# Rework of the last expert's step in the MoE loop: down-bias matmuls in four row groups, hidden transposes in another PSUM bank, and the look-ahead gather only when another sweep follows

A Trainium2 kernel in raw Bass, reviewed for correctness before it was run.

## The reference

~~~python
import math
import jax, jax.numpy as jnp
from jax import lax
import numpy as np
D_MODEL = 1024
BATCH = 1
SEQ = 256
DEPTH = 1
MEM_LEN = 256
DIFF_HEADS = 4
DIFF_HEAD_DIM = 64
DIFF_WIDTH = DIFF_HEADS * 2 * DIFF_HEAD_DIM
MOBA_HEADS = 8
MOBA_HEAD_DIM = 64
MOBA_WIDTH = MOBA_HEADS * MOBA_HEAD_DIM
MIX_WIDTH = DIFF_WIDTH + MOBA_WIDTH
MOBA_BLOCK = 256
MOBA_TOPK = 3
Q_BLOCK = 128
ROPE_THETA = 500000.0
ROT_DIM = 64 // 4
MEM_HEADS = 4
MEM_HEAD_DIM = D_MODEL // MEM_HEADS
N_EXPERTS = 32
TOP_K = 4
D_FF = D_MODEL
SWIGLU_ALPHA = 1.702
SWIGLU_LIMIT = 7.0
LN_EPS = 1e-5
RMS_EPS = 1e-5
DEEPNORM_ALPHA = (2.0 * DEPTH) ** 0.25
DEEPNORM_BETA = (8.0 * DEPTH) ** -0.25
kernel_name = "hybrid_diffattn_moba_memxattn_moe_deepnorm"
def layer_norm(x, g, b):
    xf = x.astype(jnp.float32)
    mu = jnp.mean(xf, axis=-1, keepdims=True)
    var = jnp.mean(jnp.square(xf - mu), axis=-1, keepdims=True)
    return ((xf - mu) * lax.rsqrt(var + LN_EPS) * g + b).astype(x.dtype)
def rms_norm(x, g):
    xf = x.astype(jnp.float32)
    return (xf * lax.rsqrt(jnp.mean(xf * xf, axis=-1, keepdims=True) + RMS_EPS) * g).astype(x.dtype)
def rope_tables(seq):
    inv_freq = ROPE_THETA ** (-jnp.arange(0, ROT_DIM, 2, dtype=jnp.float32) / ROT_DIM)
    ang = jnp.arange(seq, dtype=jnp.float32)[:, None] * inv_freq[None, :]
    return jnp.cos(ang), jnp.sin(ang)
def apply_partial_rope(x, cos, sin):
    half = cos.shape[-1]
    bshape = (cos.shape[0],) + (1,) * (x.ndim - 3) + (half,)
    c = cos.reshape(bshape).astype(x.dtype)
    s = sin.reshape(bshape).astype(x.dtype)
    x1, x2, rest = x[..., :half], x[..., half:2 * half], x[..., 2 * half:]
    return jnp.concatenate([x1 * c - x2 * s, x2 * c + x1 * s, rest], axis=-1)
def differential_attention(q, k, v, lam, lambda_init, subln_g):
    B, S = q.shape[0], q.shape[1]
    nqb = S // Q_BLOCK
    scale = DIFF_HEAD_DIM ** -0.5
    q_blocks = q.reshape(B, nqb, Q_BLOCK, DIFF_HEADS, 2, DIFF_HEAD_DIM).swapaxes(0, 1)
    kpos = jnp.arange(S)
    def one_block(args):
        qi, i = args
        qpos = i * Q_BLOCK + jnp.arange(Q_BLOCK)
        s = jnp.einsum('bqhcd,bkhcd->bhcqk', qi, k).astype(jnp.float32) * scale
        s = jnp.where(kpos[None, :] <= qpos[:, None], s, -jnp.inf)
        p = jax.nn.softmax(s, axis=-1)
        a = p[:, :, 0] - lam * p[:, :, 1]
        return jnp.einsum('bhqk,bkhe->bqhe', a.astype(v.dtype), v)
    o = lax.map(one_block, (q_blocks, jnp.arange(nqb)))
    o = o.swapaxes(0, 1).reshape(B, S, DIFF_HEADS, 2 * DIFF_HEAD_DIM)
    o = rms_norm(o, subln_g) * (1.0 - lambda_init)
    return o.reshape(B, S, DIFF_WIDTH)
def moba_attention(q, k, v):
    B, S, H, d = q.shape
    scale = d ** -0.5
    s_pad = -(-S // MOBA_BLOCK) * MOBA_BLOCK
    nb = s_pad // MOBA_BLOCK
    n_sel = min(MOBA_TOPK, nb)
    pad = ((0, 0), (0, s_pad - S), (0, 0), (0, 0))
    kb = jnp.pad(k, pad).reshape(B, nb, MOBA_BLOCK, H, d).transpose(0, 3, 1, 2, 4)
    vb = jnp.pad(v, pad).reshape(B, nb, MOBA_BLOCK, H, d).transpose(0, 3, 1, 2, 4)
    k_mean = jnp.mean(kb.astype(jnp.float32), axis=3)
    qh = q.transpose(0, 2, 1, 3)
    gate = jnp.einsum('bhsd,bhnd->bhsn', qh.astype(jnp.float32), k_mean)
    fully_past = jnp.arange(nb)[None, :] < (jnp.arange(S) // MOBA_BLOCK)[:, None]
    gate = jnp.where(fully_past, gate, -jnp.inf)
    _, sel = lax.top_k(gate, n_sel)
    n_chunks = S // Q_BLOCK
    def per_batch(args):
        q_b, kb_b, vb_b, sel_b = args
        def per_chunk(c):
            q0 = c * Q_BLOCK
            qc = lax.dynamic_slice_in_dim(q_b, q0, Q_BLOCK, axis=1)
            sc = lax.dynamic_slice_in_dim(sel_b, q0, Q_BLOCK, axis=1)
            qpos = q0 + jnp.arange(Q_BLOCK)
            own_blk = q0 // MOBA_BLOCK
            k_sel = jax.vmap(lambda kbh, sh: kbh[sh])(kb_b, sc)
            v_sel = jax.vmap(lambda vbh, sh: vbh[sh])(vb_b, sc)
            s_sel = jnp.einsum('hqd,hqnld->hqnl', qc, k_sel).astype(jnp.float32) * scale
            slot_valid = jnp.arange(n_sel) < own_blk
            s_sel = jnp.where(slot_valid[None, None, :, None], s_sel, -jnp.inf)
            k_own = lax.dynamic_index_in_dim(kb_b, own_blk, axis=1, keepdims=False)
            v_own = lax.dynamic_index_in_dim(vb_b, own_blk, axis=1, keepdims=False)
            s_own = jnp.einsum('hqd,hld->hql', qc, k_own).astype(jnp.float32) * scale
            kpos_own = own_blk * MOBA_BLOCK + jnp.arange(MOBA_BLOCK)
            s_own = jnp.where(kpos_own[None, None, :] <= qpos[None, :, None], s_own, -jnp.inf)
            s_all = jnp.concatenate([s_sel.reshape(H, Q_BLOCK, n_sel * MOBA_BLOCK), s_own], axis=-1)
            p = jax.nn.softmax(s_all, axis=-1).astype(v_b_dtype)
            p_sel = p[..., :n_sel * MOBA_BLOCK].reshape(H, Q_BLOCK, n_sel, MOBA_BLOCK)
            p_own = p[..., n_sel * MOBA_BLOCK:]
            return (jnp.einsum('hqnl,hqnld->hqd', p_sel, v_sel)
                    + jnp.einsum('hql,hld->hqd', p_own, v_own))
        o = lax.map(per_chunk, jnp.arange(n_chunks))
        return o.transpose(1, 0, 2, 3).reshape(H, S, d)
    v_b_dtype = v.dtype
    o = lax.map(per_batch, (qh, kb, vb, sel))
    return o.transpose(0, 2, 1, 3).reshape(B, S, MOBA_WIDTH)
def hybrid_mixer(h, w_in, lq1, lk1, lq2, lk2, subln_g, w_out, lambda_init, cos, sin):
    B, S, _ = h.shape
    proj = h @ w_in
    cuts = [DIFF_WIDTH, 2 * DIFF_WIDTH, 3 * DIFF_WIDTH,
            3 * DIFF_WIDTH + MOBA_WIDTH, 3 * DIFF_WIDTH + 2 * MOBA_WIDTH]
    dq, dk, dv, mq, mk, mv = jnp.split(proj, cuts, axis=-1)
    dq = apply_partial_rope(dq.reshape(B, S, DIFF_HEADS, 2, DIFF_HEAD_DIM), cos, sin)
    dk = apply_partial_rope(dk.reshape(B, S, DIFF_HEADS, 2, DIFF_HEAD_DIM), cos, sin)
    dv = dv.reshape(B, S, DIFF_HEADS, 2 * DIFF_HEAD_DIM)
    lam = (jnp.exp(jnp.sum(lq1.astype(jnp.float32) * lk1.astype(jnp.float32)))
           - jnp.exp(jnp.sum(lq2.astype(jnp.float32) * lk2.astype(jnp.float32))) + lambda_init)
    out_a = differential_attention(dq, dk, dv, lam, lambda_init, subln_g)
    mq = apply_partial_rope(mq.reshape(B, S, MOBA_HEADS, MOBA_HEAD_DIM), cos, sin)
    mk = apply_partial_rope(mk.reshape(B, S, MOBA_HEADS, MOBA_HEAD_DIM), cos, sin)
    mv = mv.reshape(B, S, MOBA_HEADS, MOBA_HEAD_DIM)
    out_b = moba_attention(mq, mk, mv)
    return jnp.concatenate([out_a, out_b], axis=-1) @ w_out
def memory_cross_attention(h, mem_n, w_q, w_kv, w_o):
    B, S, D = h.shape
    M = mem_n.shape[1]
    q = (h @ w_q).reshape(B, S, MEM_HEADS, MEM_HEAD_DIM)
    k, v = jnp.split(mem_n @ w_kv, 2, axis=-1)
    k = k.reshape(B, M, MEM_HEADS, MEM_HEAD_DIM)
    v = v.reshape(B, M, MEM_HEADS, MEM_HEAD_DIM)
    s = jnp.einsum('bshd,bmhd->bhsm', q, k).astype(jnp.float32) * (MEM_HEAD_DIM ** -0.5)
    p = jax.nn.softmax(s, axis=-1).astype(v.dtype)
    o = jnp.einsum('bhsm,bmhd->bshd', p, v).reshape(B, S, D)
    return o @ w_o
def clamped_swiglu(hidden):
    glu, lin = hidden[..., ::2], hidden[..., 1::2]
    glu = jnp.minimum(glu, SWIGLU_LIMIT)
    lin = jnp.clip(lin, -SWIGLU_LIMIT, SWIGLU_LIMIT)
    return glu * jax.nn.sigmoid(SWIGLU_ALPHA * glu) * (lin + 1.0)
def moe_ffn(h, w_router, b_router, w_mlp1, b_mlp1, w_mlp2, b_mlp2):
    B, S, D = h.shape
    xt = h.reshape(B * S, D)
    logits = (xt @ w_router + b_router).astype(jnp.float32)
    top_val, top_idx = lax.top_k(logits, TOP_K)
    top_w = jax.nn.softmax(top_val, axis=-1)
    combine = jnp.einsum('tk,tke->te', top_w,
                         jax.nn.one_hot(top_idx, N_EXPERTS, dtype=jnp.float32)).astype(h.dtype)
    y = jnp.zeros_like(xt)
    for e in range(N_EXPERTS):
        hid = clamped_swiglu(xt @ w_mlp1[e] + b_mlp1[e])
        y = y + combine[:, e:e + 1] * (hid @ w_mlp2[e] + b_mlp2[e])
    return y.reshape(B, S, D)
def setup_inputs(seed: int = 0) -> dict:
    key = jax.random.key(seed)
    ks = jax.random.split(key, 30)
    f32 = jnp.float32
    L, D = DEPTH, D_MODEL
    def nrm(k, shape, scale):
        return jax.random.normal(k, shape, f32) * scale
    x = nrm(ks[0], (BATCH, SEQ, D), 1.0)
    mem = nrm(ks[1], (BATCH, MEM_LEN, D), 1.0)
    w_in = jnp.concatenate([
        nrm(ks[2], (L, D, 2 * DIFF_WIDTH), D ** -0.5),
        nrm(ks[3], (L, D, DIFF_WIDTH), D ** -0.5 * DEEPNORM_BETA),
        nrm(ks[4], (L, D, 2 * MOBA_WIDTH), D ** -0.5),
        nrm(ks[5], (L, D, MOBA_WIDTH), D ** -0.5 * DEEPNORM_BETA)], axis=-1)
    diff_lambda_q1 = nrm(ks[6], (L, DIFF_HEAD_DIM), 0.1)
    diff_lambda_k1 = nrm(ks[7], (L, DIFF_HEAD_DIM), 0.1)
    diff_lambda_q2 = nrm(ks[8], (L, DIFF_HEAD_DIM), 0.1)
    diff_lambda_k2 = nrm(ks[9], (L, DIFF_HEAD_DIM), 0.1)
    diff_subln_g = 1.0 + nrm(ks[10], (L, 2 * DIFF_HEAD_DIM), 0.05)
    w_mix_out = nrm(ks[11], (L, MIX_WIDTH, D), MIX_WIDTH ** -0.5 * DEEPNORM_BETA)
    ln1_g = 1.0 + nrm(ks[12], (L, D), 0.05)
    ln1_b = nrm(ks[13], (L, D), 0.02)
    mem_ln_g = 1.0 + nrm(ks[14], (D,), 0.05)
    mem_ln_b = nrm(ks[15], (D,), 0.02)
    w_mem_q = nrm(ks[16], (L, D, D), D ** -0.5)
    w_mem_kv = jnp.concatenate([nrm(ks[17], (L, D, D), D ** -0.5),
                                nrm(ks[18], (L, D, D), D ** -0.5 * DEEPNORM_BETA)], axis=-1)
    w_mem_o = nrm(ks[19], (L, D, D), D ** -0.5 * DEEPNORM_BETA)
    ln2_g = 1.0 + nrm(ks[20], (L, D), 0.05)
    ln2_b = nrm(ks[21], (L, D), 0.02)
    w_router = nrm(ks[22], (L, D, N_EXPERTS), D ** -0.5)
    b_router = nrm(ks[23], (L, N_EXPERTS), 0.01)
    w_mlp1 = nrm(ks[24], (L, N_EXPERTS, D, 2 * D_FF), D ** -0.5)
    b_mlp1 = nrm(ks[25], (L, N_EXPERTS, 2 * D_FF), 0.01)
    w_mlp2 = nrm(ks[26], (L, N_EXPERTS, D_FF, D), D_FF ** -0.5 * DEEPNORM_BETA)
    b_mlp2 = nrm(ks[27], (L, N_EXPERTS, D), 0.01)
    ln3_g = 1.0 + nrm(ks[28], (L, D), 0.05)
    ln3_b = nrm(ks[29], (L, D), 0.02)
    return {"x": x, "mem": mem, "w_in": w_in,
            "diff_lambda_q1": diff_lambda_q1, "diff_lambda_k1": diff_lambda_k1,
            "diff_lambda_q2": diff_lambda_q2, "diff_lambda_k2": diff_lambda_k2,
            "diff_subln_g": diff_subln_g, "w_mix_out": w_mix_out, "ln1_g": ln1_g, "ln1_b": ln1_b,
            "mem_ln_g": mem_ln_g, "mem_ln_b": mem_ln_b, "w_mem_q": w_mem_q, "w_mem_kv": w_mem_kv,
            "w_mem_o": w_mem_o, "ln2_g": ln2_g, "ln2_b": ln2_b, "w_router": w_router,
            "b_router": b_router, "w_mlp1": w_mlp1, "b_mlp1": b_mlp1, "w_mlp2": w_mlp2,
            "b_mlp2": b_mlp2, "ln3_g": ln3_g, "ln3_b": ln3_b}
def reference(x, mem, w_in, diff_lambda_q1, diff_lambda_k1, diff_lambda_q2, diff_lambda_k2,
              diff_subln_g, w_mix_out, ln1_g, ln1_b, mem_ln_g, mem_ln_b, w_mem_q, w_mem_kv,
              w_mem_o, ln2_g, ln2_b, w_router, b_router, w_mlp1, b_mlp1, w_mlp2, b_mlp2,
              ln3_g, ln3_b):
    S = x.shape[1]
    cos, sin = rope_tables(S)
    mem_n = layer_norm(mem, mem_ln_g, mem_ln_b)
    h = x
    for l in range(DEPTH):
        lambda_init = 0.8 - 0.6 * math.exp(-0.3 * l)
        mix = hybrid_mixer(h, w_in[l], diff_lambda_q1[l], diff_lambda_k1[l], diff_lambda_q2[l],
                           diff_lambda_k2[l], diff_subln_g[l], w_mix_out[l], lambda_init, cos, sin)
        h = layer_norm(DEEPNORM_ALPHA * h + mix, ln1_g[l], ln1_b[l])
        xatt = memory_cross_attention(h, mem_n, w_mem_q[l], w_mem_kv[l], w_mem_o[l])
        h = layer_norm(DEEPNORM_ALPHA * h + xatt, ln2_g[l], ln2_b[l])
        ffn = moe_ffn(h, w_router[l], b_router[l], w_mlp1[l], b_mlp1[l], w_mlp2[l], b_mlp2[l])
        h = layer_norm(DEEPNORM_ALPHA * h + ffn, ln3_g[l], ln3_b[l])
    return h
_drawn_inputs = setup_inputs
def setup_inputs(seed=0):
    import zlib
    import numpy as np
    out = dict(_drawn_inputs(seed))
    spreads = {}
    factors = {'diff_lambda_q1': 4.148,
     'diff_lambda_k2': 8.0,
     'mem_ln_g': 8.0,
     'mem_ln_b': 4.79,
     'b_router': 3.45,
     'b_mlp1': 8.0,
     'b_mlp2': 8.0,
     'ln3_b': 2.931}
    for name, (base, spread) in spreads.items():
        noise = np.random.default_rng([zlib.crc32(name.encode()), seed]).standard_normal(out[name].shape)
        drawn = base * np.exp(spread * noise) if base else spread * noise
        out[name] = __import__('jax').numpy.asarray(drawn.astype(out[name].dtype))
    for name, factor in factors.items():
        out[name] = (out[name] * factor).astype(out[name].dtype)
    return out
~~~

## The kernel before

This version passed the check below.

Parts that the change does not touch are left out, as marked.

~~~python
from contextlib import ExitStack
import math
import numpy as np
import concourse.bass as bass
from concourse import mybir
F32 = mybir.dt.float32
F32R = mybir.dt.float32r
BF16 = mybir.dt.bfloat16
I32 = mybir.dt.int32
ALU = mybir.AluOpType
ACT = mybir.ActivationFunctionType
AX = mybir.AxisListType
ds = bass.ds
P = 128
D = 1024
S = 256
NT = S // P
KC = D // P
HD = 64
MAPS = 16
GROUP = 4
SEG = 3 * P
SCALE = HD ** -0.5
MEM_HEADS = 4
MEM_SCALE = (D // MEM_HEADS) ** -0.5
ROT = 8
E = 32
TOPK = 4
SLOTS = 64
FF = 1024
LIMIT = 7.0
SW_ALPHA = 1.702
EPS = 1e-5
ALPHA = 2.0 ** 0.25
LAMBDA_INIT = 0.2
BIG = 1e30
PIECES = 6
UP_PIECES = 4
NSLOT = 2 * PIECES
PLACE = [0, 2, 4, 6, 8, 12, 10, 14, 18, 16, 20, 22]
EARLY = {12: [0], 33: [1], 38: [2], 42: [3], 57: [4]}
UNITS = 4
RAW = 8
SPLIT = 6
BY_TILE = [(t, q) for t in range(NT) for q in range(2)]
BY_HALF = [(t, q) for q in range(2) for t in range(NT)]
C_ID, C_IOTA, C_HOT, C_MASK, C_COS, C_SIN, C_TRI = 0, 128, 192, 225, 609, 625, 641
C_KEPT, C_TRIG_END, C_END = 225, 641, 769
BLOCKS = [("in", b) for b in range(6)] + [("kv", 2), ("kv", 3), ("out", 0), ("out", 1), ("kv", 0), ("kv", 1),
# ... lines 50 to 105 left out
def decoder_layer(nc, a):
# ... lines 107 to 109 left out
    with ExitStack() as ctx:
        def sb(name, shape, dt=F32):
            return ctx.enter_context(nc.sbuf_tensor(name, shape, dt))
        def sem(name):
            return ctx.enter_context(nc.semaphore(name))
        banks = [ctx.enter_context(nc.psum_tensor(f"bank{i}", [P, 512], F32)) for i in range(8)]
# ... lines 116 to 156 left out
        mem_s = sb("mem_s", [P, 4, MEM_HEADS, 2])
        ident = const[:, C_ID:C_ID + P]
        iota = const[:, C_IOTA:C_IOTA + SLOTS]
        ring = sb("ring", [P, 2 * NSLOT, 2048])
        ring_at = nc.sbuf_base - (2 * NSLOT) * 8192
        def at_place(name, shape, dt, place, skip=0):
            return nc.alloc_sbuf_tensor_at(name, shape, dt, offset=ring_at + 8192 * place + skip)
        qk_raw = at_place("qk_raw", [P, NT, 2, 512], F32, 3)
        qT = at_place("qT", [P, 4, S], F32, 4)
        kT = at_place("kT", [P, 4, S], F32, 4, 4096)
        v = at_place("v", [P, NT, D], F32, 6)
        aT = at_place("aT", [P, GROUP, SEG], F32, 7)
        left_m = at_place("left_m", [P, 2, KC, S], F32R, 8)
        mem_o = at_place("mem_o", [P, NT, D], F32, 10)
        bias_f = at_place("bias_f", [96, 2 * FF], F32, 10)
        vm = at_place("vm", [P, NT, D], F32, 11)
        left = at_place("left", [P, 2, KC, S], F32R, 12)
        left_o = left
        w_raw = at_place("w_raw", [P, RAW, 2, 512], F32, 14)
        w_low = at_place("w_low", [P, RAW, 2, 512], F32R, 14)
        w_high = at_place("w_high", [P, SPLIT, 2, 512], F32R, 18)
        gb = at_place("gb", [P, 2, D], F32, 21)
        h = at_place("h", [P, NT, D], F32, 22)
        last_gb = at_place("last_gb", [P, 2, D], F32, PLACE[0])
        result = at_place("result", [P, NT, D], F32, PLACE[0] + 1)
        filled_to = {}
        def in_place(name, shape, dt, place):
            size = math.prod(shape[1:]) * (2 if dt == BF16 else 4)
            at = filled_to.get(place, 0)
            filled_to[place] = at + size
            assert at + size <= 8192
            return at_place(name, shape, dt, place, at)
        trig = in_place("trig", [P, C_TRIG_END - C_KEPT], F32, 5)
        sub_g = in_place("sub_g", [P, P], F32, 5)
        lam_in = in_place("lam_in", [P, 4, HD], F32, 5)
        rope_tmp = in_place("rope_tmp", [P, 4, NT, 8, ROT], F32, 5)
        square = in_place("square", [P, P], F32, 5)
        router_in_rows = in_place("router_in_rows", [P, KC, E], F32, 5)
        router_b = in_place("router_b", [P, KC, E], F32, 5)
        cols2 = in_place("cols2", [P, 2, KC], F32, 5)
        router_sums = in_place("router_sums", [P, 2, E], F32, 5)
        ranks_early = in_place("ranks_early", [P, 2, P], BF16, 23)
        tri = in_place("tri", [P, P], F32, 23)
        tables_early = in_place("tables_early", [P, KC + 2, E], F32, 23)
        b_router = in_place("b_router", [P, E], F32, 23)
        b2 = at_place("b2", [E, D], F32, PLACE[0])
        wtT = at_place("wtT", [E, S], F32, PLACE[0], 4096)
        mask = trig[:, 0:SEG]
        filled = [sem(f"bank_filled{i}") for i in range(8)]
        drained = [sem(f"bank_drained{i}") for i in range(8)]
        x_in = [sem(f"x_in{i}") for i in range(2 * NT)]
        mem_in = [sem(f"mem_in{t}") for t in range(NT)]
        ident_in, const_in, tri_in = sem("ident_in"), sem("const_in"), sem("tri_in")
        gb_in, last_gb_in = sem("gb_in"), sem("last_gb_in")
        small_in, bias_in, router_in, b2_in = sem("small_in"), sem("bias_in"), sem("router_in"), sem("b2_in")
        unit_in = [sem(f"unit_in{i}") for i in range(RAW)]
        high_ready, low_ready = sem("high_ready"), sem("low_ready")
        unit_used = sem("unit_used")
        left_high = sem("left_high")
        bias_split = sem("bias_split")
        sums_ready, folded_ready = sem("sums_ready"), sem("folded_ready")
        first_ready, first_half, x_half_ready = sem("first_ready"), sem("first_half"), sem("x_half_ready")
        wt_ready, wt_turned, wtT_ready = sem("wt_ready"), sem("wt_turned"), sem("wtT_ready")
        bias_added = sem("bias_added")
        bias_cast, bias_rest = sem("bias_cast"), sem("bias_rest")
        pool_step, dve_step = sem("pool_step"), sem("dve_step")
# ... lines 223 to 235 left out
        pick_ready, pick_w_ready = sem("pick_ready"), sem("pick_w_ready")
        gathered, x_e_ready = sem("gathered"), sem("x_e_ready")
        up_done, up_read = sem("up_done"), sem("up_read")
        glu_ready, sig_ready, act_ready, hid_ready = sem("glu_ready"), sem("sig_ready"), sem("act_ready"), sem("hid_ready")
        turned, back_ready, scattered = sem("turned"), sem("back_ready"), sem("scattered")
        hid_turned, hidT_ready = sem("hid_turned"), sem("hidT_ready")
        down_done, y_ready = sem("down_done"), sem("y_ready")
        pos_moved, all_added = sem("pos_moved"), sem("all_added")
        out_written = sem("out_written")
        h1_moved, tables_moved = sem("h1_moved"), sem("tables_moved")
        def bank_for(pe, *name):
            b, n = plan[name]
            if n:
                pe.wait_ge(drained[b], n)
            return banks[b]
        def filled_by(*name):
            return filled[plan[name][0]]
        def drained_by(*name):
            return drained[plan[name][0]]
        def wait_filled(eng, *name):
            b, n = plan[name]
            eng.wait_ge(filled[b], n + 1)
            return banks[b]
        def wait_drained(eng, *name):
            b, n = plan[name]
# ... lines 261 to 282 left out
        def _(sp):
# ... lines 284 to 350 left out
            def wait_piece_used(before, k):
                if k == UP_PIECES - 1:
                    sp.wait_ge(up_done, before + 1)
                elif k == PIECES - 1:
                    sp.wait_ge(down_done, before + 1)
                else:
                    sp.wait_ge(pieces_used, before * (PIECES - 2) + (k + 1 if k < UP_PIECES else k))
            def prefetch(slots):
                for at in slots:
                    free_slot(at)
                    load(at // PIECES, at % PIECES, at)
            for u in range(RAW, UNITS * len(BLOCKS)):
# ... lines 363 to 369 left out
                    for i in range(3):
                        sp.dma_start(bias_f[E * i:E * (i + 1), :], a["b_mlp1"][0]).then_inc(bias_in, 16)
                if u == 56:
                    sp.wait_ge(ln_ready, 8)
                    load_gains(a["ln2_g"], a["ln2_b"])
                prefetch(EARLY[u] if u in EARLY else [])
            prefetch([6, 11, 7, 8, 5, 9, 10])
            def load_expert(e, before, parity, pieces=range(PIECES)):
                for k in pieces:
                    wait_piece_used(before, k)
                    load(e, k, PIECES * parity + k)
            load_expert(2, 0, 0)
            load_expert(3, 1, 1)
            with sp.Fori(1, E // 2 - 2) as i:
                for parity in range(2):
                    load_expert(sp.snap(2 * i + parity + 2), sp.snap(2 * i + parity), parity)
            load_expert(E - 2, E - 4, 0)
            wait_piece_used(E - 2, 0)
            sp.dma_start(b2[:, :], a["b_mlp2"][0]).then_inc(b2_in, 16)
            load_expert(E - 1, E - 3, 1)
            sp.wait_ge(sweeps_ready, 1)
            sweeps = sp.value_load(sweeps_i[0:1, 0:1], min_val=1, max_val=S // SLOTS)
            with sp.If(sweeps > 1):
                sp.wait_ge(bias_added, 1)
                with sp.Fori(0, sp.snap(sweeps - 1)) as s:
                    with sp.Fori(0, E // 2) as i:
                        for parity in range(2):
                            load_expert(sp.snap(2 * i + parity), sp.snap(s * E + 2 * i + (E - 2 + parity)), parity)
            sp.wait_ge(up_done, sp.snap(sweeps * E))
            for i, name in enumerate(("ln3_g", "ln3_b")):
                sp.dma_start(last_gb[:, i, :], row(a[name])).then_inc(last_gb_in, 16)
            for t in range(NT):
                for q in range(2):
                    sp.wait_ge(ln_ready, 12 + 2 * t + q + 1)
                    sp.dma_start(a["out"][0, P * t:P * (t + 1), 512 * q:512 * (q + 1)],
                                 result[:, t, 512 * q:512 * (q + 1)]).then_inc(out_written, 16)
            sp.wait_ge(out_written, 16 * 2 * NT)
# ... lines 407 to 424 left out
        def _(pe):
            def turn_rows(name, src, t, q):
                b = bank_for(pe, name, t, q)
                for j in range(4):
                    c = 4 * q + j
                    last = pe.transpose(b[:, P * j:P * (j + 1)], src[:, t, P * c:P * (c + 1)], ident)
                last.then_inc(filled_by(name, t, q), 1)
            def turned_rows(name):
                def before(c):
                    if c % 4 == 0:
                        for t in range(NT):
                            wait_drained(pe, name, t, c // 4)
                return before
            def three_passes(out, stationary, moving, start, stop):
                pe.matmul(out, stationary[0], moving[0], start=start, stop=False)
                pe.matmul(out, stationary[1], moving[0], start=False, stop=False)
                return pe.matmul(out, stationary[0], moving[1], start=False, stop=stop)
            def weights(u, c, cols):
                return [w_high[:, (u + 2) % SPLIT, c % 2, cols], w_low[:, u % RAW, c % 2, cols]]
            def project_rows(blk, act_, names, before=None, by_tile=False, between=None):
                b = [bank_for(pe, *names[t]) for t in range(NT)]
                for tiles in ([[0], [1]] if by_tile else [[0, 1]]):
                    for c in range(KC):
# ... lines 448 to 460 left out
                        if c % 2 and c < KC - 1 and tiles[-1] == NT - 1:
                            mm.then_inc(unit_used, 1)
            def project_cols(blk, act_, name, cb, before=None):
                b = [bank_for(pe, name, cb, j) for j in range(4)]
                for c in range(KC):
# ... lines 466 to 647 left out
            def gather_first(t, q):
                for c in range(4 * q, 4 * q + 4):
                    at = 2 * P * (c // 2) + c % 2
                    mm = pe.matmul(banks[3 + 4 * q][:, SLOTS * c:SLOTS * (c + 1)], h2[:, t, at:at + 2 * P - 1:2],
                                   pick_first[:, t, :], start=(t == 0 and c % 4 == 0), stop=(t == 1 and c % 4 == 3))
                return mm
            project_rows(15, left_o, (("mo", 1, 0), ("mo", 1, 1)), by_tile=True, between=between)
            logits(0, range(0, 2))
            turn_sums(1, 1)
# ... lines 657 to 659 left out
            pe.wait_ge(mask_ready, 1)
            pe.matmul(b[:, 0:E], tri_b[:, :], mask_b[:, 0, :], start=True, stop=True).then_inc(filled_by("rank", 0), 1)
            pe.wait_ge(drained[3], bank_jobs[3])
            pe.wait_ge(first_ready, 1)
# ... lines 664 to 666 left out
            pe.wait_ge(mask_ready, 3)
            pe.matmul(b[:, 0:E], ones_b[:, :], mask_b[:, 0, :], start=True, stop=False)
            pe.matmul(b[:, 0:E], tri_b[:, :], mask_b[:, 1, :], start=False, stop=True)
            pe.matmul(b[:, E:2 * E], ones_b[:, :], mask_b[:, 0, :], start=True, stop=False)
            pe.matmul(b[:, E:2 * E], ones_b[:, :], mask_b[:, 1, :], start=False, stop=True)\
                .then_inc(filled_by("rank", 1), 1)
            bank_for(pe, "Y", 1, 1)
# ... lines 674 to 677 left out
            pe.wait_ge(ln_ready, 12)
            gather_first(1, 1).then_inc(gathered, 1)
            up, ty, xg = banks[0:2], banks[2], banks[3]
            acc = [[banks[4 + 2 * t + g] for g in range(2)] for t in range(NT)]
            for i in range(3):
                pe.wait_ge(drained[i], bank_jobs[i])
            def gather():
                for c in range(KC):
                    for n in range(6):
                        t, part = n // 3, n % 3
                        at = 2 * P * (c // 2) + c % 2
                        mm = pe.matmul(xg[:, SLOTS * c:SLOTS * (c + 1)], h_parts[:, t, part, at:at + 2 * P - 1:2],
                                       pick[:, t, :], start=(n == 0), stop=(n == 5))
                mm.then_inc(gathered, 1)
            def scatter(last, first=False):
                for t in range(NT):
                    for g in range(2):
                        rows = slice(64 * g, 64 * g + SLOTS)
                        mm = pe.matmul(acc[t][g][:, :], back[rows, t, :], y_e[rows, :], start=first, stop=last)
                        if last:
                            mm.then_inc(all_added, 1)
                if not last:
                    mm.then_inc(scattered, 1)
            def add_tokens(part):
                for t in range(NT):
                    for g in range(2):
                        pe.matmul(acc[t][g][:, :], ident_b[:, :], h_parts[:, t, part, 512 * g:512 * (g + 1)],
                                  start=False, stop=False)
            def turn_weights():
                for t in range(NT):
                    mm = pe.transpose(ty[0:E, P * t:P * (t + 1)], wt[:, t, 0:E], ident)
                mm.then_inc(wt_turned, 1)
            def add_down_bias(t):
                pe.wait_ge(wtT_ready, 1)
                pe.wait_ge(b2_in, 16)
                for g in range(2):
                    mm = pe.matmul(acc[t][g][:, :], wtT[:, P * t:P * (t + 1)], b2[:, 512 * g:512 * (g + 1)],
                                   start=False, stop=False)
                return mm
            def exchange(now, before, second):
                pe.wait_ge(pick_w_ready, now)
                if before is not None:
                    pe.wait_ge(y_ready, before)
                for t in range(NT):
                    mm = pe.transpose(ty[:, P * t:P * (t + 1)], pick_w[:, t, :], ident)
                mm.then_inc(turned, 1)
                if before is not None:
                    pe.wait_ge(back_ready, before)
                    if second:
                        for t in range(NT):
                            for g in range(2):
                                bank_for(pe, "Y", t, g)
                    scatter(False, second)
            def gather_next(now):
                pe.wait_ge(pick_ready, now)
                gather()
            def serve(now, before, piece, first=False, second=False, tokens=False, ending=False):
                pe.wait_ge(hot_ready, now)
                pe.wait_ge(up_read, now)
                for n in range(2):
                    for g in range(2):
                        col = 1024 * g + 512 * n
                        mm = pe.matmul(up[n][64 * g:64 * g + SLOTS, :], hot[:, :], bias_parts[:, col:col + 512],
                                       start=True, stop=False)
                        if first and n == 0 and g == 0:
                            mm.then_inc(scattered, 1)
                mm.then_inc(hot_used, 1)
                pe.wait_ge(x_half_ready if first else x_e_ready, now)
                for k in range(KC):
                    if k % 2 == 0:
                        at = piece(k // 2)
                    if first and k == 4:
                        pe.wait_ge(x_e_ready, 1)
                    for n in range(2):
                        for g in range(2):
                            col = 2048 * (k % 2) + 1024 * g + 512 * n
                            mm = pe.matmul(up[n][64 * g:64 * g + SLOTS, :], x_e[:, k, :],
                                           slot(at)[:, col:col + 512], start=False, stop=(k == KC - 1))
                    if k % 2:
                        mm.then_inc(pieces_used if k < KC - 1 else up_done, 1)
                    if tokens and k % 2 and k < KC - 1:
                        add_tokens(k // 2)
                    if ending and k == 0:
                        gather_next(now)
                    if ending and k == 1:
                        pe.wait_ge(y_ready, before)
                        turn_weights()
                    if ending and k == 3:
                        add_down_bias(0)
                    if ending and k == 5:
                        add_down_bias(1).then_inc(bias_added, 1)
                exchange(now, before, second)
                if not ending:
                    if first:
                        for t in range(NT):
                            pe.wait_ge(part_ready[t], 3)
                    gather_next(now)
                pe.wait_ge(hid_ready, now)
                pe.wait_ge(back_ready, now)
                for q in range(4):
                    mm = pe.transpose(ty[:, P * q:P * (q + 1)], glu[:, q:512:4], ident)
                mm.then_inc(hid_turned, 1)
                pe.wait_ge(hidT_ready, now)
                for u in range(2):
                    at = piece(UP_PIECES + u)
                    for c in range(4):
                        for g in range(2):
                            mm = pe.matmul(ty[64 * g:64 * g + SLOTS, :],
                                           hidT[:, P * c + 64 * u:P * c + 64 * u + SLOTS],
                                           slot(at)[:, D * c + 512 * g:D * c + 512 * (g + 1)],
                                           start=(u == 0 and c == 0), stop=(u == 1 and c == 3))
                    mm.then_inc(pieces_used if u == 0 else down_done, 1)
            def piece_of(parity, loads):
                def piece(k):
                    pe.wait_ge(piece_in[PIECES * parity + k], loads)
                    return PIECES * parity + k
                return piece
            serve(1, None, piece_of(0, 16), first=True)
            serve(2, 1, piece_of(1, 16), second=True)
            with pe.Fori(1, E // 2 - 1) as i:
                for parity in range(2):
                    before = pe.snap(2 * i + parity)
                    serve(pe.snap(before + 1), before, piece_of(parity, pe.snap(16 * i + 16)))
            serve(E - 1, E - 2, piece_of(0, 8 * E), tokens=True)
            serve(E, E - 1, piece_of(1, 8 * E), ending=True)
            pe.wait_ge(sweeps_ready, 1)
            sweeps = pe.value_load(sweeps_i[0:1, 0:1], min_val=1, max_val=S // SLOTS)
            with pe.If(sweeps > 1):
                with pe.Fori(1, sweeps) as s:
                    with pe.Fori(0, E // 2) as i:
                        for parity in range(2):
                            before = pe.snap(s * E + 2 * i + parity)
                            serve(pe.snap(before + 1), before,
                                  piece_of(parity, pe.snap(s * (8 * E) + 16 * i + 16)))
            served = pe.snap(sweeps * E)
            pe.wait_ge(y_ready, served)
            pe.wait_ge(back_ready, served)
            scatter(True)
        @block.scalar
        def _(act):
            def bias_part(i):
                if i == 0:
                    act.wait_ge(bias_in, 16 * 3)
                else:
                    act.wait_ge(bias_rest, i)
                rows = slice(0, 96 - E * i)
                act.activation(bias_parts[rows, :], bias_f[rows, :], ACT.Copy)\
                    .then_inc(bias_cast if i < 2 else bias_split, 1)
            def copy_rows(name, dst, tiles):
                for t, q in tiles:
                    b = wait_filled(act, name, t, q)
                    act.activation(dst[:, 4 * q:4 * q + 4, P * t:P * (t + 1)],
                                   b[:, :].rearrange("p (c n) -> p c n", c=4), ACT.Copy).then_inc(drained_by(name, t, q), 1)
            units = [0]
            def split(count):
                for _ in range(count):
# ... lines 834 to 836 left out
                    if u >= SPLIT:
                        wait_unit_used(act, u - SPLIT)
                    act.activation(w_high[:, (u + 2) % SPLIT], w_raw[:, u % RAW], ACT.Copy).then_inc(high_ready, 1)
            def split_rows(name, dst, tiles):
                for t, q in tiles:
                    b = wait_filled(act, name, t, q)
                    act.activation(dst[:, 0, 4 * q:4 * q + 4, P * t:P * (t + 1)],
                                   b[:, :].rearrange("p (c n) -> p c n", c=4), ACT.Copy).then_inc(left_high, 1)
            def copy_to(dst, *name):
                b = wait_filled(act, *name)
                act.activation(dst, b[:, 0:512], ACT.Copy).then_inc(drained_by(*name), 1)
            def copy_heads(kind):
                for t in range(NT):
                    b = wait_filled(act, "T" + kind, t)
                    src = b[:, :].rearrange("p (j n) -> p j n", j=4)
                    to = qT if kind[1] == "q" else kT
                    act.activation(to[:, :, P * t:P * (t + 1)], src, ACT.Copy).then_inc(drained_by("T" + kind, t), 1)
            def exps(g):
                act.wait_ge(max_ready, g + 1)
                for t in range(NT):
                    for i in range(GROUP):
                        at = scores[:, g % 2, i, 0:P] if t == 0 else scores[:, g % 2, i, P:SEG]
                        last = act.activation(at, at, ACT.Exp, bias=top_max[:, g, t, i:i + 1], scale=SCALE,
                                              accum_out=sums[:, g, t, i:i + 1])
                last.then_inc(exp_ready, 1)
            def copy_probs(j):
                b = wait_filled(act, "TA", j)
                if j >= GROUP:
                    wait_filled(act, "PV", j - GROUP)
                act.activation(aT[:, j % GROUP, :], b[:, 0:SEG], ACT.Copy).then_inc(drained_by("TA", j), 1)
            def copy_raw(index, kind):
                for t in range(NT):
                    copy_to(qk_raw[:, t, index, :], kind, t)
            def copy_cols(name, cb, dst):
                for j in range(4):
                    b = wait_filled(act, name, cb, j)
                    act.activation(dst[:, 4 * cb + j, :], b[:, 0:S], ACT.Copy).then_inc(drained_by(name, cb, j), 1)
            def split_pair(hd):
                b = wait_filled(act, "PM", hd)
# ... lines 876 to 965 left out
            for t in range(NT):
                act.activation(h2[:, t, :], h[:, t, :], ACT.Copy).then_inc(h1_moved, 1)
            act.wait_ge(folded_ready, 1)
            act.activation(late_tables, tables_early[:, :, :], ACT.Copy).then_inc(tables_moved, 1)
            act.activation(ranks_late[:, :, :], ranks_early[:, :, :], ACT.Copy).then_inc(tables_moved, 1)
            copy_rows("rT", rT, [(0, 0), (1, 0), (0, 1), (1, 1)])
            def h_part(part, t):
                if part:
                    act.wait_ge(rest_ready[t], part)
                else:
                    act.wait_ge(ln_ready, 8 + 2 * (t + 1))
                    wait_filled(act, "lg", 1)
                act.activation(h_parts[:, t, part, :], h2[:, t, :], ACT.Copy)\
                    .then_inc(part_ready[t], 1)
            def take_tokens(q=None):
                chunks = slice(0, KC) if q is None else slice(4 * q, 4 * q + 4)
                act.activation(x_e[:, chunks, :], banks[7 if q else 3][:, :].rearrange("p (c n) -> p c n", c=KC)[:, chunks, :], ACT.Copy)\
                    .then_inc(x_half_ready if q == 0 else x_e_ready, 1)
            h_part(0, 0)
            act.wait_ge(first_half, 1)
            take_tokens(0)
            act.wait_ge(gathered, 1)
            take_tokens(1)
            act.wait_ge(best_ready, 2)
            for t in range(NT):
                last = act.activation(route[:, 2, t, :], lg[:, t, :], ACT.Exp, bias=small[:, t:t + 1], scale=1.0)
            last.then_inc(route_exp, 1)
            h_part(0, 1)
            h_part(1, 0)
            h_part(1, 1)
            h_part(2, 0)
            h_part(2, 1)
            def finish_expert(now, nxt):
                act.wait_ge(glu_ready, now)
                act.activation(sig, glu, ACT.Sigmoid, scale=SW_ALPHA).then_inc(sig_ready, 1)
                act.wait_ge(gathered, nxt)
                take_tokens()
                act.wait_ge(hid_turned, now)
                act.activation(hidT, banks[2][:, :], ACT.Copy).then_inc(hidT_ready, 1)
                act.wait_ge(down_done, now)
                act.activation(y_e[:, :], banks[2][:, :], ACT.Copy).then_inc(y_ready, 1)
            with act.Fori(0, E - 1) as e:
                finish_expert(act.snap(e + 1), act.snap(e + 2))
            act.wait_ge(wt_turned, 1)
            act.activation(wtT[:, :], banks[2][0:E, 0:S], ACT.Copy).then_inc(wtT_ready, 1)
            finish_expert(E, E + 1)
            act.wait_ge(sweeps_ready, 1)
            sweeps = act.value_load(sweeps_i[0:1, 0:1], min_val=1, max_val=S // SLOTS)
            with act.If(sweeps > 1):
                with act.Fori(1, sweeps) as s:
                    with act.Fori(0, E) as e:
                        finish_expert(act.snap(s * E + e + 1), act.snap(s * E + e + 2))
        @block.vector
        def _(dve):
            steps = [0]
            def step(ins):
                steps[0] += 1
                ins.then_inc(dve_step, 1)
                dve.wait_ge(dve_step, steps[0])
            def copy_rows(name, dst, tiles):
                for t, q in tiles:
                    b = wait_filled(dve, name, t, q)
                    dve.tensor_copy(dst[:, 4 * q:4 * q + 4, P * t:P * (t + 1)],
                                    b[:, :].rearrange("p (c n) -> p c n", c=4)).then_inc(drained_by(name, t, q), 1)
            units, turns = [0], [0]
            def split(count):
                for _ in range(count):
                    u = units[0]
# ... lines 1034 to 1041 left out
            def split_rows(name, dst, tiles):
                for t, q in tiles:
                    b = wait_filled(dve, name, t, q)
                    at = (slice(4 * q, 4 * q + 4), slice(P * t, P * (t + 1)))
                    low_part(dst[:, 1, at[0], at[1]], b[:, :].rearrange("p (c n) -> p c n", c=4),
                             dst[:, 0, at[0], at[1]], name, t, q)
            def half_stats(n, q, src):
                return dve.bn_stats(stats[:, n % 2, q, :], src)
            def variance(n):
                step(dve.bn_aggr(mv_ln[:, n, :], stats[:, n % 2, :, :].rearrange("p a b -> p (a b)")))
                dve.tensor_scalar(ln_s[:, n, 0:1], mv_ln[:, n, 1:2], EPS / ALPHA ** 2 if n >= 6 else EPS, None, ALU.add).then_inc(var_ready, 1)
            def apply_norm(n, x, src, gb=gb):
                halves = [slice(0, 512), slice(512, D)]
                for q in range(2):
                    step(dve.scalar_tensor_tensor(out=x[:, halves[q]], in0=src[q], scalar=mv_ln[:, n, 0:1],
# ... lines 1057 to 1071 left out
            def token_logits(t):
# ... lines 1073 to 1079 left out
                step(dve.max(best[:, t, :], lg[:, t, :]))
                dve.tensor_scalar(small[:, t:t + 1], best[:, t, 0:1], -1.0, None, ALU.mult).then_inc(best_ready, 1)
                step(dve.memset(best[:, t, TOPK:8], 3e38))
                step(dve.match_replace(route[:, 0, t, :], best[:, t, :], lg[:, t, :], -BIG))
# ... lines 1084 to 1095 left out
            def choose_first(t):
                dve.tensor_scalar(pick_first[:, t, :], iota, pos[:, t, 0:1], None, ALU.is_equal).then_inc(first_ready, 1)
            def residual(name, cb, t, h=h):
                b = wait_filled(dve, name, cb, t)
# ... lines 1100 to 1129 left out
            def mask_group(g):
# ... lines 1131 to 1138 left out
                step(dve.tensor_reduce(top_max[:, g, 1, :], scores[:, g % 2, :, P:SEG], AX.X, ALU.max))
                dve.tensor_scalar(top_max[:, g], top_max[:, g], -SCALE, None, ALU.mult).then_inc(max_ready, 1)
            def invert(g):
                dve.wait_ge(exp_ready, g + 1)
# ... lines 1143 to 1335 left out
            step(dve.tensor_scalar(pos[:, :, E:E + 1], pos[:, :, 0:1], -float(SLOTS), None, ALU.add))
            dve.wait_ge(gathered, 1)
            choose_weighted(0)
            for part in range(2):
# ... lines 1340 to 1346 left out
            with dve.Fori(0, sweeps) as s:
                with dve.Fori(0, E) as e:
                    now = dve.snap(s * E + e + 1)
                    nxt = dve.snap(now + 1)
                    dve.wait_ge(gathered, now)
                    choose(e + 1)
                    dve.wait_ge(up_done, now)
                    for n in range(2):
                        hid = banks[n][:, :].rearrange("p (j c) -> p j c", c=2)
# ... lines 1356 to 1360 left out
                    last.then_inc(up_read, 1)
                    dve.wait_ge(up_read, nxt)
                    dve.scalar_tensor_tensor(out=lin, in0=lin, scalar=1.0, in1=glu, op0=ALU.add, op1=ALU.mult)\
                        .then_inc(act_ready, 1)
                    dve.wait_ge(act_ready, now)
                    dve.wait_ge(sig_ready, now)
                    dve.tensor_tensor(glu, lin, sig, ALU.mult).then_inc(hid_ready, 1)
                    dve.wait_ge(turned, now)
                    dve.wait_ge(scattered, now)
                    dve.tensor_copy(back[:, :, :], banks[2][:, 0:S].rearrange("p (t n) -> p t n", t=NT))\
                        .then_inc(back_ready, 1)
                    choose_weighted(e + 1)
                    dve.wait_ge(hot_used, now)
                    mark(e + 1)
                dve.wait_ge(pick_w_ready, s * E + E + 1)
                dve.tensor_scalar(pos[:, :, :], pos[:, :, :], -float(SLOTS), None, ALU.add).then_inc(pos_moved, 1)
                dve.wait_ge(pos_moved, s + 1)
            for t in range(NT):
# ... lines 1379 to 1385 left out
_INS = ["x", "mem", "w_in", "diff_lambda_q1", "diff_lambda_k1", "diff_lambda_q2", "diff_lambda_k2", "diff_subln_g",
        "w_mix_out", "ln1_g", "ln1_b", "mem_ln_g", "mem_ln_b", "w_mem_q", "w_mem_kv", "w_mem_o", "ln2_g", "ln2_b",
        "w_router", "b_router", "w_mlp1", "b_mlp1", "w_mlp2", "b_mlp2", "ln3_g", "ln3_b"]
def kernel(**inputs):
# ... lines 1390 to 1393 left out
    for name in _INS:
# ... lines 1395 to 1398 left out
        args[name] = nc.dram_tensor(f"in_{name}", x.shape, mybir.dt.from_np(x.dtype), kind="ExternalInput").ap()
    for name in ("ln2_g", "ln2_b"):
        cols = np.ascontiguousarray(np.asarray(inputs[name])[0].reshape(KC, P).T)
        arrays[f"in_{name}_cols"] = cols
        args[name + "_cols"] = nc.dram_tensor(f"in_{name}_cols", cols.shape, F32, kind="ExternalInput").ap()
    c = shape_constants()
    arrays["in_const"] = c
    args["const"] = nc.dram_tensor("in_const", c.shape, F32, kind="ExternalInput").ap()
    args["out"] = nc.dram_tensor("out", (1, S, D), F32, kind="ExternalOutput").ap()
# ... lines 1408 to 1410 left out
~~~

## The change

The change shortens the TensorE work around the last expert. The down-projection bias is laid out as four copies in 32-partition groups, with the combine weights turned into matching groups, so that four small matmuls can use four separate row tiles and go to four different banks. The hidden-state transposes move from bank 2 to `up[0]`, so they no longer wait for DVE to copy `back` out of bank 2. The gather for a following sweep, and ScalarE's copy of its result, run only when `sweeps` is above one.

~~~diff
--- before.py
+++ after.py
@@ -198,10 +198,10 @@
         ranks_early = in_place("ranks_early", [P, 2, P], BF16, 23)
         tri = in_place("tri", [P, P], F32, 23)
         tables_early = in_place("tables_early", [P, KC + 2, E], F32, 23)
         b_router = in_place("b_router", [P, E], F32, 23)
-        b2 = at_place("b2", [E, D], F32, PLACE[0])
-        wtT = at_place("wtT", [E, S], F32, PLACE[0], 4096)
+        b2 = at_place("b2", [P, D], F32, PLACE[0])
+        wtT = at_place("wtT", [P, P], F32, PLACE[0], 4096)
         mask = trig[:, 0:SEG]
         filled = [sem(f"bank_filled{i}") for i in range(8)]
         drained = [sem(f"bank_drained{i}") for i in range(8)]
         x_in = [sem(f"x_in{i}") for i in range(2 * NT)]
@@ -384,9 +384,10 @@
                 for parity in range(2):
                     load_expert(sp.snap(2 * i + parity + 2), sp.snap(2 * i + parity), parity)
             load_expert(E - 2, E - 4, 0)
             wait_piece_used(E - 2, 0)
-            sp.dma_start(b2[:, :], a["b_mlp2"][0]).then_inc(b2_in, 16)
+            for i in range(2 * NT):
+                sp.dma_start(b2[E * i:E * (i + 1), :], a["b_mlp2"][0]).then_inc(b2_in, 16)
             load_expert(E - 1, E - 3, 1)
             sp.wait_ge(sweeps_ready, 1)
             sweeps = sp.value_load(sweeps_i[0:1, 0:1], min_val=1, max_val=S // SLOTS)
             with sp.If(sweeps > 1):
@@ -703,18 +704,19 @@
                     for g in range(2):
                         pe.matmul(acc[t][g][:, :], ident_b[:, :], h_parts[:, t, part, 512 * g:512 * (g + 1)],
                                   start=False, stop=False)
             def turn_weights():
-                for t in range(NT):
-                    mm = pe.transpose(ty[0:E, P * t:P * (t + 1)], wt[:, t, 0:E], ident)
+                for i in range(2 * NT):
+                    mm = pe.matmul(ty[E * i:E * (i + 1), 0:P], wt[:, i // 2, 0:E], ident, start=True, stop=True)
                 mm.then_inc(wt_turned, 1)
-            def add_down_bias(t):
-                pe.wait_ge(wtT_ready, 1)
-                pe.wait_ge(b2_in, 16)
-                for g in range(2):
-                    mm = pe.matmul(acc[t][g][:, :], wtT[:, P * t:P * (t + 1)], b2[:, 512 * g:512 * (g + 1)],
-                                   start=False, stop=False)
-                return mm
+            def add_down_bias():
+                pe.wait_ge(b2_in, 16 * 2 * NT)
+                for t in range(NT):
+                    for g in range(2):
+                        rows = slice(E * (2 * t + g), E * (2 * t + g + 1))
+                        mm = pe.matmul(acc[t][g][:, :], wtT[rows, :], b2[rows, 512 * g:512 * (g + 1)],
+                                       start=False, stop=False)
+                mm.then_inc(bias_added, 1)
             def exchange(now, before, second):
                 pe.wait_ge(pick_w_ready, now)
                 if before is not None:
                     pe.wait_ge(y_ready, before)
@@ -756,28 +758,26 @@
                     if k % 2:
                         mm.then_inc(pieces_used if k < KC - 1 else up_done, 1)
                     if tokens and k % 2 and k < KC - 1:
                         add_tokens(k // 2)
-                    if ending and k == 0:
-                        gather_next(now)
                     if ending and k == 1:
                         pe.wait_ge(y_ready, before)
                         turn_weights()
-                    if ending and k == 3:
-                        add_down_bias(0)
-                    if ending and k == 5:
-                        add_down_bias(1).then_inc(bias_added, 1)
+                if ending:
+                    pe.wait_ge(wtT_ready, 1)
                 exchange(now, before, second)
-                if not ending:
+                if ending:
+                    add_down_bias()
+                else:
                     if first:
                         for t in range(NT):
                             pe.wait_ge(part_ready[t], 3)
                     gather_next(now)
                 pe.wait_ge(hid_ready, now)
+                for q in range(4):
+                    mm = pe.transpose(up[0][:, P * q:P * (q + 1)], glu[:, q:512:4], ident)
+                mm.then_inc(hid_turned, 1)
                 pe.wait_ge(back_ready, now)
-                for q in range(4):
-                    mm = pe.transpose(ty[:, P * q:P * (q + 1)], glu[:, q:512:4], ident)
-                mm.then_inc(hid_turned, 1)
                 pe.wait_ge(hidT_ready, now)
                 for u in range(2):
                     at = piece(UP_PIECES + u)
                     for c in range(4):
@@ -798,22 +798,26 @@
                 for parity in range(2):
                     before = pe.snap(2 * i + parity)
                     serve(pe.snap(before + 1), before, piece_of(parity, pe.snap(16 * i + 16)))
             serve(E - 1, E - 2, piece_of(0, 8 * E), tokens=True)
-            serve(E, E - 1, piece_of(1, 8 * E), ending=True)
             pe.wait_ge(sweeps_ready, 1)
             sweeps = pe.value_load(sweeps_i[0:1, 0:1], min_val=1, max_val=S // SLOTS)
-            with pe.If(sweeps > 1):
+            serve(E, E - 1, piece_of(1, 8 * E), ending=True)
+            def last_scatter(served):
+                pe.wait_ge(y_ready, served)
+                pe.wait_ge(back_ready, served)
+                scatter(True)
+            with pe.If(sweeps < 2):
+                last_scatter(E)
+            with pe.Else():
+                gather_next(E)
                 with pe.Fori(1, sweeps) as s:
                     with pe.Fori(0, E // 2) as i:
                         for parity in range(2):
                             before = pe.snap(s * E + 2 * i + parity)
                             serve(pe.snap(before + 1), before,
                                   piece_of(parity, pe.snap(s * (8 * E) + 16 * i + 16)))
-            served = pe.snap(sweeps * E)
-            pe.wait_ge(y_ready, served)
-            pe.wait_ge(back_ready, served)
-            scatter(True)
+                last_scatter(pe.snap(sweeps * E))
         @block.scalar
         def _(act):
             def bias_part(i):
                 if i == 0:
@@ -994,25 +998,28 @@
             h_part(1, 0)
             h_part(1, 1)
             h_part(2, 0)
             h_part(2, 1)
-            def finish_expert(now, nxt):
+            def finish_expert(now, nxt=None):
                 act.wait_ge(glu_ready, now)
                 act.activation(sig, glu, ACT.Sigmoid, scale=SW_ALPHA).then_inc(sig_ready, 1)
-                act.wait_ge(gathered, nxt)
-                take_tokens()
+                if nxt is not None:
+                    act.wait_ge(gathered, nxt)
+                    take_tokens()
                 act.wait_ge(hid_turned, now)
-                act.activation(hidT, banks[2][:, :], ACT.Copy).then_inc(hidT_ready, 1)
+                act.activation(hidT, banks[0][:, :], ACT.Copy).then_inc(hidT_ready, 1)
                 act.wait_ge(down_done, now)
                 act.activation(y_e[:, :], banks[2][:, :], ACT.Copy).then_inc(y_ready, 1)
             with act.Fori(0, E - 1) as e:
                 finish_expert(act.snap(e + 1), act.snap(e + 2))
             act.wait_ge(wt_turned, 1)
-            act.activation(wtT[:, :], banks[2][0:E, 0:S], ACT.Copy).then_inc(wtT_ready, 1)
-            finish_expert(E, E + 1)
+            act.activation(wtT[:, :], banks[2][:, 0:P], ACT.Copy).then_inc(wtT_ready, 1)
+            finish_expert(E)
             act.wait_ge(sweeps_ready, 1)
             sweeps = act.value_load(sweeps_i[0:1, 0:1], min_val=1, max_val=S // SLOTS)
             with act.If(sweeps > 1):
+                act.wait_ge(gathered, E + 1)
+                take_tokens()
                 with act.Fori(1, sweeps) as s:
                     with act.Fori(0, E) as e:
                         finish_expert(act.snap(s * E + e + 1), act.snap(s * E + e + 2))
         @block.vector
~~~

## The check

The check is the build for the chip, then a run in the instruction-level simulator with its race detector on. The run must end, and the outputs must be finite and agree with the reference within bounds. The ways it can end:

A. it passes
B. a data race: two accesses to the same memory (SBUF, PSUM or DRAM) that nothing orders, a PSUM bank conflict among them
C. a semaphore race: a wait that different increments can meet, or an increment or clear that is not ordered with a wait and can change what the wait sees
D. deadlock or hang: instructions wait on each other for ever, whether the build finds the cycle, the simulator stops, or the run times out
E. NaN or inf turns up in an output or on the way
F. wrong values: finite, but they differ from the reference by more than the check allows
G. a read of memory that was never written or still holds another tile's data, or an access out of bounds
H. the build refuses the kernel: no space, an operand or instruction that the hardware rules do not allow, or a check of the builder such as low-precision accumulation
I. the chip stops the program with an error

## The review, before the run

**Ring place 0, least trusted.** Three tensors share these bytes.
- `b2` is `[P, D]` fp32 at `PLACE[0]`, bytes 0 to 4095 of each partition.
- `wtT` is `[P, P]` at skip 4096, bytes 4096 to 4607.
- `last_gb` is `[P, 2, D]` at `PLACE[0]`, all 8192 bytes.

So `last_gb[:, 0, :]` covers `b2`, and the start of `last_gb[:, 1, :]` covers `wtT`.

SP loads `last_gb` after `sp.wait_ge(up_done, sp.snap(sweeps * E))`. SP's only wait on `bias_added` is inside `with sp.If(sweeps > 1):`. With 256 tokens, top 4 of 32 experts, the mean load is 32 against 64 slots, so `sweeps` is most likely 1 and that wait is skipped.

Before the change, `up_done` was enough. `add_down_bias(0)` ran at k == 3 and `add_down_bias(1)` at k == 5. Both came ahead of the k == 7 matmul that raises `up_done` to E, and so did PE's waits on `wtT_ready` and `b2_in`.

Now the k loop ends with `up_done` = 32. Only then does PE wait for `wtT_ready`, run `exchange` (two transposes and four scatter matmuls), wait for `b2_in` at 64, and read `b2[rows, ...]` and `wtT[rows, :]`. SP is released at 32, before all of that. Three pairs meet on these bytes, and the first two have lost their order:
- the `last_gb` DMA write against PE's reads of `b2` and `wtT`;
- the `last_gb` DMA write against ScalarE's write of `wtT`, because PE observes `wtT_ready` only after `up_done`;
- the `last_gb` DMA against the four `b2` DMAs: SP never waits for `b2_in`, but before `up_done` reaches 32 PE waits through `piece_in` for expert E-1's loads, which SP issues on the same queue after them.

No other semaphore leads from `add_down_bias` to SP before the load. With two or more sweeps, `bias_added` would cover it.

**Bank 2.** `turn_weights` waits for `y_ready` of expert E-1, so ScalarE has finished reading. Its four outputs lie in four quadrants, so each `start=True` clears only its own. `exchange` overwrites the bank after `wtT_ready`. The down matmuls still wait for `back_ready`. Safe.

**Bank 0.** The hidden transposes wait for `hid_ready`. DVE issues that after `dve.wait_ge(up_read, nxt)`, so its reads of `up` are over. ScalarE copies `banks[0]` into `hidT`, and PE waits for `hidT_ready` before it can reach the next expert's bias matmuls. Safe.

**Accumulator banks.** The four bias matmuls use row groups 0, 32, 64 and 96 and write four different banks with `start=False`. Row group 2t+g holds the weights of tile t, which matches `i // 2` in `turn_weights`. Values are right if the operands survive.

**Gather counts.** `gather_first` gives 1, and serves 1 to E-1 bring the count to E. ScalarE's `finish_expert(E - 1, E)` is met, and `finish_expert(E)` skips the wait. With more sweeps, PE's `Else` gathers to E+1 and ScalarE takes it before its loop. DVE waits up to `sweeps * E`, which is always reached.

**Other counts.** `b2_in` gets 4 × 16 = 64, the amount waited for. `wait_piece_used(E - 2, 0)` needs 30 × 4 + 1 = 121, which expert E-2's first piece pair supplies, so the wider `b2` does not overwrite live weights. No deadlock found.

**Build.** The doubts are `pe.Else()` and start partition 96. The skill's TensorE page lists 96 as a legal tile position, and all these operands are 32 rows. The small tensors fit their place.

**Numerics.** Turning the weights with an fp32 identity matmul instead of a transpose should stay well inside bounds.

Chances: A 4%, B 77%, C 2%, D 3%, E 1%, F 4%, G 2%, H 6%, I 1%.

Forecast: B.

## The result

The version failed with a data race.

~~~text
RaceCondition: Single-core race (core 0)
WRITE(last_gb_65) without proper synchronization with prior op READ(b2_80) which is PE instruction #4727, but this WRITE is only synchronized with PE instructions through #4720. The current op is SDMA packets on HWDGE queue of SP (qSPDynamicHW) engines 0,1,2,3,4,5,6,7,8,9,10,11,12,13,14,15 (#287 on engine 0).
Prior Instruction I-2896 :  PE Matmult wait:S[b2_in]>=64 out=[dt.float32@bank4_set:[[512, 128], [1, 512]]] in=[dt.float32@b2_80_set:[[1024, 32], [1, 512]], dt.float32@wtT_81_set:[[128, 32], [1, 128]]] start_tensor_calc=False stop_tensor_calc=False tile_size=(32, 128) tile_position=(0, 0) 
Current Instruction I-566 :  SP DMACopy wait:S[up_done]>=R[SP_tmp_562] out=[dt.float32@last_gb_65_set:[[2048, 128], [1, 1024]]] in=[dt.float32@in_ln3_g_set:[[0, 128], [1, 1024]]] queue=qSPDynamicHW mode=Copy oob_is_err=True cce_op=AluOpType.bypass single_packet=False ant_dge_precooked=True  update:S[last_gb_in]+=16
~~~

## The repair

A later version passed the same check. Against the failing version:

~~~diff
--- before.py
+++ after.py
@@ -171,19 +171,19 @@
         bias_f = at_place("bias_f", [96, 2 * FF], F32, 10)
         vm = at_place("vm", [P, NT, D], F32, 11)
         left = at_place("left", [P, 2, KC, S], F32R, 12)
         left_o = left
         w_raw = at_place("w_raw", [P, RAW, 2, 512], F32, 14)
         w_low = at_place("w_low", [P, RAW, 2, 512], F32R, 14)
         w_high = at_place("w_high", [P, SPLIT, 2, 512], F32R, 18)
         gb = at_place("gb", [P, 2, D], F32, 21)
         h = at_place("h", [P, NT, D], F32, 22)
-        last_gb = at_place("last_gb", [P, 2, D], F32, PLACE[0])
+        last_gb = at_place("last_gb", [P, 2, D], F32, PLACE[1])
         result = at_place("result", [P, NT, D], F32, PLACE[0] + 1)
         filled_to = {}
         def in_place(name, shape, dt, place):
             size = math.prod(shape[1:]) * (2 if dt == BF16 else 4)
             at = filled_to.get(place, 0)
             filled_to[place] = at + size
             assert at + size <= 8192
             return at_place(name, shape, dt, place, at)
         trig = in_place("trig", [P, C_TRIG_END - C_KEPT], F32, 5)
~~~

## Why

**The fault.** `b2` and `last_gb` start at the same byte. `b2 = at_place("b2", [P, D], F32, PLACE[0])` fills the first 4096 bytes of place 0 in each partition, and `wtT` follows at skip 4096. `last_gb = at_place("last_gb", [P, 2, D], F32, PLACE[0])` fills all 8192 bytes of that place. `last_gb[:, 0, :]` therefore lies exactly on `b2`, and the start of `last_gb[:, 1, :]` lies on `wtT`.

This overlay is older than the change. SP starts the load after `sp.wait_ge(up_done, sp.snap(sweeps * E))`. Earlier, `add_down_bias(0)` ran at `k == 3` and `add_down_bias(1)` at `k == 5` of the last expert's up-projection. The matmul that raises `up_done` is at `k == 7`, and PE writes complete in program order. `up_done` reaching 32 therefore meant that `b2` and `wtT` had been read.

The change moved `add_down_bias()` behind the `k` loop and behind `exchange(now, before, second)`. SP's wait stayed as it was. The only wait on `bias_added` in SP stands inside `with sp.If(sweeps > 1):`. A run with more than one sweep would have taken that wait, so the report implies that `sweeps` was 1 here.

**The message.** The current operation reads `in_ln3_g`, so it is the first `last_gb` DMA. It waits on `up_done` and writes 1024 elements per partition. The prior operation writes bank 4 with `tile_position=(0, 0)`. That is `acc[0][0]` with rows 0 to 31, the first of the four bias matmuls.

The write is ordered only through PE instruction #4720. If that is the matmul which raises `up_done`, `exchange` adds two transposes and four scatter matmuls, #4721 to #4726. The first bias matmul is then #4727, the number reported.

**The repair.** One line changes: `last_gb` moves to `PLACE[1]`, which is place 2. It no longer shares a byte with `b2` or `wtT`. That removes the reported pair, and also the pair the checker did not name: ScalarE's write of `wtT` against the `last_gb` DMAs.

The wait on `up_done` is enough for the new place. Place 2 belongs to ring slot 1, piece 1 of the even experts. Its last reader is the up-projection of expert E-2, before the last expert's `up_done`. PE had waited for that slot's load through `piece_in`. The two users of place 0 no longer meet, so this is a cure and does not merely silence the check. `result` stays at place 1 and is not touched.

The other edited lines are unchanged in the passing version. The row groups, the hidden transposes in `up[0]`, the conditional gather and the `If`/`Else` are therefore not at fault. Widening `b2` to 128 partitions is not the cause either, since the overlay existed with 32.

Another repair is a `sp.wait_ge(bias_added, 1)` ahead of the `last_gb` loads in every case (not run). It would hold the load back until the bias matmuls are done.

**Not settled.** The run stops at its first race. It does not show whether the values would have been wrong, nor whether the pair with ScalarE's write of `wtT` would have been reported.

## On a chip

It could do harm: if the `last_gb` data lands before the bias matmuls read, `ln3_g` is multiplied in as the down bias, and the output is wrong with no error. The Trainium skill's DMA page gives about 0.6 µs to the first byte on this path, while PE has only two transposes, four matmuls and some waits to get through, so neither order can be counted on. The missing order rests on the code; no chip run is shown.

## The review in hindsight

The review was right in both letter and cause. The deciding step was to list every tensor on place 0 with its byte range, and then ask what `up_done` still proved once the bias matmuls had moved: "Only then does PE wait for `wtT_ready`, run `exchange` (two transposes and four scatter matmuls)". Those six instructions match the gap between #4720 and #4727 in the message.

It also saw that `bias_added` is waited for only when `sweeps > 1`. It called one sweep "most likely" from the mean load of 32 tokens against 64 slots, which is an estimate and not a proof. The report bears it out.

Of the three pairs it named, the run shows the first, for `b2`. The repair separates all three. The places it closed as safe, namely banks 0 and 2, the gather counts and the `b2_in` count, are unchanged in the version that passes.

## What to carry to other kernels

When a read moves to a later point, look for every semaphore raised between its old and new places and ask who used that semaphore as proof that the read was over. Buffers laid over one another by explicit offsets are where this bites: list all tensors on the bytes, and find the wait that orders each next writer after every earlier reader and writer. A wait inside a conditional branch does not protect the path that skips the branch.
